# Two-layer transformer trunk with grouped attention, gated attention and feed-forward layers

A Trainium2 kernel in Tile, and a series of changes to it. Each change is traced through the code, then its result is given.

The kernel keeps 512 tokens of width 1024 in `h` as four blocks of 128 and runs two attention layers, each followed by a feed-forward layer whose products use sums of operand blocks. In most products each fp32 operand is split into a high and a low F32R part, which `mm3` multiplies into PSUM; the object `W` loads and splits weights ahead of their use. In the second attention, 32 units `(j, i)`, eight head pairs times four query blocks, pass through scores, exponent, normalisation, transpose and `f_pv` on passes of one loop over `n`. Tiles come from rotating tags (16 `t8`, 10 `t4`, 8 `t2` slots and 8 PSUM banks), and dependencies tracked per tile order the engines. `Final` adds the last normalised product to `h` and stores each block to the output.

## The inputs

The reference program's inputs, by name, type and shape:

~~~text
x: float32 [1, 512, 1024]
norm_gains: float32 [2, 4, 1024]
w_qkv_a: float32 [1, 1024, 2304]
w_o_a: float32 [1, 768, 1024]
w_q_b: float32 [1, 1024, 1024]
w_o_b: float32 [1, 1024, 1024]
kv_norm: float32 [1024]
w_kvf: float32 [1024, 2064]
b_f: float32 [16]
w_up: float32 [2, 1024, 5632]
conv_w: float32 [2, 3, 5632]
conv_b: float32 [2, 5632]
w_down: float32 [2, 2816, 1024]
~~~

## The kernel

This version passes the check below. Parts that the changes do not touch are left out, as marked.

~~~python
from contextlib import ExitStack
from itertools import chain
import concourse.bass as bass
import concourse.tile as tile
from concourse import mybir
from concourse.masks import make_identity
from concourse._compat import with_exitstack
F32 = mybir.dt.float32
F32R = mybir.dt.float32r
BF16 = mybir.dt.bfloat16
AF = mybir.ActivationFunctionType
ALU = mybir.AluOpType
D = 1024
T = 512
NB = 4
KD = D // 128
HD = 64
DFF = 2816
NF = DFF // 128
EPS = 1e-6
NEG = -1e30
BIG = 3.0e38
PAIRS = tuple(range(2, 20, 2))
ND = NF // 2
LAST = 3
# ... lines 26 to 39 left out
    def high(self, minus=False):
        if self.n_split < len(self.pieces):
            self.load(self.n_split + 1 + self.ahead_dma)
            raw, pair = self.raw.pop(self.n_split), self.new_pair()
            scales = self.scales.get(self.n_split)
            if scales is None:
                self.nc.scalar.copy(pair[:, 0], raw)
            else:
                for i, g in enumerate(scales):
                    s = slice(i * 1024 // len(scales), (i + 1) * 1024 // len(scales))
                    self.nc.scalar.activation(pair[:, 0, s], raw[:, s], AF.Identity, scale=g)
            self.half_done.append((raw, pair))
            if minus:
                self.minus()
# ... lines 54 to 56 left out
    def low(self):
        if self.half_done:
            raw, pair = self.half_done.pop()
            scales = self.scales.get(self.n_split)
            if scales is None:
                self.nc.vector.tensor_tensor(pair[:, 1], raw, pair[:, 0].bitcast(F32), ALU.subtract)
            else:
                for i, g in enumerate(scales):
                    s = slice(i * 1024 // len(scales), (i + 1) * 1024 // len(scales))
                    self.nc.vector.scalar_tensor_tensor(pair[:, 1, s], raw[:, s], g, pair[:, 0, s].bitcast(F32),
                                                        ALU.mult, ALU.subtract)
            self.ready[self.n_split] = (pair[:, 0], pair[:, 1])
            self.n_split += 1
# ... lines 70 to 74 left out
    def low_added(self):
        if self.half_done:
            raw, pair = self.half_done.pop()
            self.nc.gpsimd.dma_start(pair[:, 1], raw, accum_op=ALU.add)
            self.ready[self.n_split] = (pair[:, 0], pair[:, 1])
            self.n_split += 1
# ... lines 81 to 92 left out
def trunk_kernel(ctx, tc, x, norm_gains, w_qkv_a, w_o_a, w_q_b, w_o_b, kv_norm, w_kvf, b_f,
# ... lines 94 to 96 left out
    cst = ctx.enter_context(tc.tile_pool(name="cst", bufs=1))
    p8 = ctx.enter_context(tc.tile_pool(name="p8", bufs=16))
    p4 = ctx.enter_context(tc.tile_pool(name="p4", bufs=10))
    p2 = ctx.enter_context(tc.tile_pool(name="p2", bufs=8))
    sml = ctx.enter_context(tc.tile_pool(name="sml", bufs=6))
    psp = ctx.enter_context(tc.tile_pool(name="psp", bufs=8, space=bass.MemoryType.PSUM))
    def t8(shape, dt=F32, name="t8"):
        return p8.tile(shape, dt, tag="t8", name=name)
    def t4(shape, dt=F32, name="t4"):
        return p4.tile(shape, dt, tag="t4", name=name)
    def t2(shape, dt=F32, name="t2"):
        return p2.tile(shape, dt, tag="t2", name=name)
    def bank(shape, name="bank"):
        return psp.tile(shape, F32, tag="ps", name=name)
    def small(n, name):
        return sml.tile([128, n], F32, tag=name, name=name)
    xv, outv = x[0], out[0]
    def cols(w, k0, nk, c0, nc_):
        return w[k0 * 128:(k0 + nk) * 128, c0:c0 + nc_].rearrange("(k p) c -> p k c", p=128)
    wqkv = w_qkv_a[0]
    pieces = []
    def add(f):
        pieces.append(f)
    for g in range(3):
        for s in range(4):
            def f(raw, g=g, s=s):
                v = raw.rearrange("p (k t c) -> p k t c", k=2, t=2)
                src = wqkv.rearrange("(k p) (t c) -> p k t c", p=128, c=256)
# ... lines 125 to 135 left out
    def add_cols(w, c):
        add(lambda raw, c=c: [(raw.rearrange("p (k c) -> p k c", k=8), cols(w, 0, 8, c, 128))])
    def add_block(w, q, c):
        add(lambda raw, q=q, c=c: [(raw.rearrange("p (k c) -> p k c", k=4), cols(w, 4 * q, 4, c, 256))])
# ... lines 140 to 176 left out
    W = Weights(nc, new_raw, lambda: t8([128, 2, 1024], F32R, name="w"), pieces)
    ctx.enter_context(tc.manual_schedule())
    h = cst.tile([128, NB, D], F32, name="h")
    def load_x(b):
        sp.dma_start(h[:, b, :], xv[b * 128:(b + 1) * 128, :])
# ... lines 182 to 185 left out
    eps_t = cst.tile([128, 1], F32, name="eps_t")
    dve.memset(eps_t, EPS)
    g_row = sml.tile([8, 128], F32, tag="grow", name="g_row", bufs=1)
# ... lines 189 to 204 left out
    act.activation(sml.tile([128, 1], F32, tag="sd", name="warm"), eps_t, AF.Sqrt)
    ident = cst.tile([128, 128], F32, name="ident")
# ... lines 207 to 210 left out
    gcol0 = sml.tile([128, 8], F32, tag="gcol0", name="gcol0", bufs=1)
    dve.tensor_copy(gcol0, pg0)
    warm_up(5)
    def columns(*ks):
        return [gcol0[:, k:k + 1] for k in ks]
# ... lines 216 to 220 left out
    mask0 = cst.tile([128, 256], F32, name="mask0")
    mask2 = cst.tile([128, 128], F32, name="mask2")
# ... lines 223 to 227 left out
    same = cst.tile([128, 4], F32, name="same")
# ... lines 229 to 249 left out
    def by_half(gain):
        return [gain[:, s] for s in H2]
    class Mix:
        def __init__(self, gain):
            self.gain, self.st = gain, {}
        def half(self, b, n, hf, o):
            self.part(b, n, o, H2[hf], n == 1)
        def part(self, b, n, o, s, last):
            if n == 0:
                self.st[b] = (small(2, "ss"), t4([128, D], name="mix"), small(1, "sd"), small(1, "vr"))
            ss, m, sd, v = self.st[b]
            junk = t2([128, 512], BF16, name="junk")
            act.activation(junk[:, :s.stop - s.start], o, AF.Square, scale=1.0 / 32, accum_out=ss[:, n % 2:n % 2 + 1])
            if last:
                act.activation(sd, ss[:, n % 2:n % 2 + 1], AF.Sqrt, bias=v)
            elif n == 0:
                dve.tensor_scalar(v, ss[:, 0:1], EPS, None, ALU.add)
            else:
                dve.tensor_tensor(v, v, ss[:, n % 2:n % 2 + 1], ALU.add)
            dve.tensor_tensor(m[:, s], o, self.gain[:, s], ALU.mult)
        def add(self, b, parts=(slice(0, D),), done=None):
            _, m, sd, _ = self.st.pop(b)
            r = small(1, "rs")
            dve.reciprocal(r, sd)
            for s in parts:
                dve.scalar_tensor_tensor(h[:, b, s], m[:, s], r, h[:, b, s], ALU.mult, ALU.add)
                if done is not None:
                    done(s)
# ... lines 278 to 281 left out
    def transpose_in(b, xn, xT):
# ... lines 283 to 293 left out
        def plain(v):
            for t, pt in zip(v, pts):
                act.copy(t[:, :, s], pt)
        return plain
    def xs(xT, kc, s):
        return xT[0][kc // 4][:, kc % 4, s], xT[1][kc // 4][:, kc % 4, s]
# ... lines 300 to 304 left out
    ALL, LO, HI = slice(0, 512), slice(0, 256), slice(256, 512)
    class Proj:
# ... lines 307 to 309 left out
        def weight(self, kc):
            while len(self.w) <= kc:
                self.w[len(self.w)] = W.get()
            return self.w[kc]
        def step(self, kc, b, hf):
# ... lines 315 to 319 left out
            mm3(self.banks[b, hf], ah[:, s], al[:, s], w[0][:, H2[hf]], w[1][:, H2[hf]], kc == 0, kc == self.KC - 1)
        def both(self, kc, b):
            if (kc, b) not in self.done:
                self.done.add((kc, b))
                for hf in range(2):
                    self.step(kc, b, hf)
        def finish(self, bd, ahead, hook=None):
            n = self.KC - self.R
            if hook is None:
                for kc in range(n):
                    for b in range(NB):
                        self.both(kc, b)
                    self.w[kc] = None
            else:
                self.weight(n - 1)
                for b in range(NB):
                    if b == 2:
                        hook()
                    for kc in range(n):
                        self.both(kc, b)
            for b in range(NB):
                for hf in range(2):
                    for i in range(self.R):
                        if b == 0 and hf == 0:
                            W.ahead = ahead + self.R - i
                        self.step(n + i, b, hf)
                    bd.half(b, hf, hf, self.banks[b, hf])
            W.ahead = 4
    class Boundary:
        order = (0, 1, 2, 3)
        narrow = False
        def __init__(self, gain_mix, gain_next, name):
# ... lines 352 to 354 left out
        def half(self, i, n, hf, o):
            b = self.order[i]
            self.mix.half(b, n, hf, o)
            if n == 0:
                if i >= 2:
                    self.transpose(self.order[i - 2])
                if i >= 1:
                    self.norm(self.order[i - 1])
            else:
                self.mix.add(b)
# ... lines 365 to 367 left out
        def transpose(self, b):
            if self.xT is None:
                self.xT = new_xT(self.name)
            return transpose_in(b, self.xn.pop(b), self.xT)
    class SharedBoundary(Boundary):
        order = (2, 3, 0, 1)
        def __init__(self, gain_mix, gains, name):
            super().__init__(gain_mix, None, name)
            self.gains = gains
        def half(self, i, n, hf, o):
            b = self.order[i]
            self.mix.half(b, n, hf, o)
            if (i, n) == (3, 0):
                self.transpose(self.order[1], lambda: self.norm(self.order[2]))
            elif n == 0 and i >= 1:
                self.norm(self.order[i - 1])
            if n == 1:
                self.mix.add(b)
            if (i, n) == (2, 1):
                self.transpose(self.order[0])
        def norm(self, b):
            self.r[b] = rstd_h(b)
            self.xn[b] = xn = t4([128, D], name="xn")
            dve.tensor_scalar(xn, h[:, b, :], self.r[b], None, ALU.mult)
        def transpose(self, b, later=None):
            if self.xT is None:
                self.xT = new_xT(self.name)
                self.nT = [t8([128, 4, T], name=f"nT{i}") for i in range(2)]
            xn, s = self.xn.pop(b), slice(b * 128, b * 128 + 128)
            pts, xfs = [], []
            for i in range(2):
                pt = bank([128, 4, 128], name="xt_ps")
                for k in range(4):
                    pe.transpose(pt[:, k, :], xn[:, (4 * i + k) * 128:(4 * i + k + 1) * 128], ident)
                xf = t2([128, 4, 128], name="xf")
                dve.tensor_tensor(xf, pt, self.gains[:, 4 * i:4 * i + 4, None].to_broadcast([128, 4, 128]), ALU.mult)
                pts.append(pt)
                xfs.append(xf)
            for i, xf in enumerate(xfs):
                hi, lo = self.xT[0][i][:, :, s], self.xT[1][i][:, :, s]
                act.copy(hi, xf)
                dve.tensor_tensor(lo, xf, hi.bitcast(F32), ALU.subtract)
            if later is not None:
                later()
            for i, pt in enumerate(pts):
                act.copy(self.nT[i][:, :, s], pt)
        def second(self, xT, kc):
            n, g = self.nT[kc // 4][:, kc % 4, :], self.gains[:, 8 + kc:9 + kc]
            hi, lo = xs(xT, kc, ALL)
            act.activation(hi, n, AF.Identity, scale=g)
            dve.scalar_tensor_tensor(lo, n, g, hi.bitcast(F32), ALU.mult, ALU.subtract)
    class Final:
        order = (2, 3, 0, 1)
        narrow = True
        def __init__(self, gain_mix):
            self.mix = Mix(gain_mix)
        def out(self, b):
            self.mix.add(b, H2, lambda s: sp.dma_start(outv[b * 128:(b + 1) * 128, s], h[:, b, s]))
        def half(self, i, n, hf, o):
            self.mix.half(self.order[i], n, hf, o)
            if n and i != NB - 2:
                self.out(self.order[i])
        def part(self, b, n, o, c0):
            self.mix.part(b, n, o, slice(c0, c0 + o.shape[-1]), n == 2)
            if n == 0:
                self.out(self.order[NB - 2])
            if n == 2:
                self.out(b)
    def first_products(bd, n, begin):
        bd.norm(3)
        outs = [bank([128, T], name="first") for _ in range(n)]
        ws = []
        for i, o in enumerate(outs):
            ws.append(W.get())
            feat_mm(ws[i], bd.xT, o, LO)
            if i == 0:
                W.ahead, W.ahead_dma = 1, 2
                plain = bd.transpose(2)
            if i == 1:
                begin()
                v = [t8([128, 4, T], name=f"xsum{i}") for i in range(2)]
                plain(v)
            if i == 2:
                for t, hi, lo in zip(v, *bd.xT):
                    dve.tensor_tensor(t[:, :, LO], hi[:, :, LO].bitcast(F32), lo[:, :, LO].bitcast(F32), ALU.add)
                bd.transpose(3)(v)
        for w, o in zip(ws, outs):
            feat_mm(w, bd.xT, o, HI)
        return outs, v
    def load_conv(l):
        rows = t2([44, 4, 128], name="cv_rows")
        for j in range(3):
            sp.dma_start(rows[:, j, :], conv_w[l, j].rearrange("(c p) -> c p", p=128))
        sp.dma_start(rows[:, 3, :], conv_b[l].rearrange("(c p) -> c p", p=128))
        return rows
    def conv_columns(rows):
# ... lines 464 to 466 left out
        cp = sml.tile([128, 4, 44], F32, tag="conv", name="conv", bufs=1)
        dve.tensor_copy(cp, pc)
        return cp
    def down_sums(pairs, place, queue, lag, behind):
        live, n = [], len(pairs)
        for i in range(n + lag + behind):
            if i < n:
                l, j = pairs[i]
                a, b = place()
                live.append((a, b))
                r = w_down[l][j * 256:j * 256 + 256, :].rearrange("(c p) d -> c p d", p=128)
                sp.dma_start(a, r[0])
                sp.dma_start(b[:, 0:512], r[1, :, 512:1024])
                sp.dma_start(b[:, 512:1024], r[1, :, 0:512])
            if 0 <= i - lag < n:
                a, b = live[i - lag]
                dve.tensor_tensor(a[:, 0:512], a[:, 512:1024], a[:, 0:512], ALU.subtract)
                dve.tensor_tensor(a[:, 512:1024], b[:, 0:512], a[:, 512:1024], ALU.subtract)
                dve.tensor_tensor(b[:, 0:512], b[:, 0:512], a[:, 0:512], ALU.subtract)
                dve.tensor_tensor(b[:, 512:1024], b[:, 512:1024], b[:, 0:512], ALU.subtract)
            i -= lag + behind
            if i >= 0:
                l, j = pairs[i]
                for q, t in enumerate(live[i]):
                    queue.dma_start(dT[l][j, :, q * 1024:q * 1024 + 1024], t)
            yield
# ... lines 493 to 495 left out
    def in_two():
        return [t4([128, 1024], name="dsums") for _ in range(2)]
    def ffn(l, bd, cp, nxt, gain, ahead):
# ... lines 499 to 506 left out
        class Chunk:
# ... lines 508 to 519 left out
            def product(self):
                c = self.c
                if c - 1 in hc:
                    pool.dma_start(hD[c - 1], hc.pop(c - 1))
                hc[c] = t2([128, T], name="hc")
                dve.tensor_tensor(hc[c], self.bb[:, 0, :], self.bb[:, 1, :], ALU.mult)
                del self.bb
        xT = None
        XA, XB = [], []
# ... lines 529 to 542 left out
        def X(i):
            return xT[0][i], xT[1][i]
        class Pair:
            def __init__(self, c):
                self.c, self.t, self.f = c, {}, {}
            def take(self, *keys):
                self.f.update(zip(keys, W.take(len(keys))))
            def add(self, key, a, b, op, out=None):
                f = self.f
                f[key] = out if out is not None else t4([128, 1024], name="wsum")
                dve.tensor_tensor(f[key], f[a], f[b], op)
# ... lines 554 to 561 left out
            def high(self, key, added=False):
                self.t[key] = w = t8([128, 2, 1024], F32R, name="w")
                act.copy(w[:, 0], self.f[key])
                if added:
                    act.activation(w[:, 1], self.f[key], AF.Copy, scale=-1.0)
                    pool.dma_start(w[:, 1], self.f[key], accum_op=ALU.add)
            def low(self, key):
                w = self.t[key]
                dve.tensor_tensor(w[:, 1], self.f[key], w[:, 0].bitcast(F32), ALU.subtract)
            def prod(self, key, outs, x, s, start=False):
                w = self.t.pop(key).rearrange("p s (k c) -> p s k c", k=4)
                for i, o in enumerate(outs):
                    half_mm(o, w[:, :, :, i * 128:i * 128 + 128], x, s, start)
# ... lines 575 to 609 left out
            def sum_4(self):
                for i, (g, v) in enumerate(zip(self.G, self.V)):
                    dve.tensor_tensor(v[:, HI], g[:, HI], self.k7[:, i], ALU.add)
                del self.k7
# ... lines 614 to 617 left out
            def chunks(self):
                bb = []
                def room(i):
                    if not bb:
                        bb.append(t8([128, 2, 2, T], name="bb"))
                    return bb[0][:, i]
                return [Chunk(self.c + i, (self.G[i], self.V[i]), lambda i=i: room(i)) for i in range(2)]
        acts, one, two, raws, later2 = {}, {}, {}, {}, {}
        H = slice(0, 512), slice(512, 1024)
        a11, s1_, s3_, s2_ = (slice(i * 256, i * 256 + 256) for i in range(4))
        def pair_load(j):
            if j < ND:
                acts[j] = k = t8([128, 1024], name="dact")
                sp.dma_start(k[:, 0:512], hD[2 * j])
                sp.dma_start(k[:, s2_], hD[2 * j + 1, :, 256:512])
        def pair_sums(j):
            pair_load(j + 1)
            k = acts[j]
            dve.tensor_tensor(k[:, s3_], k[:, a11], k[:, s1_], ALU.subtract)
            dve.tensor_tensor(k[:, s1_], k[:, s1_], k[:, s2_], ALU.add)
            dve.tensor_tensor(k[:, s2_], k[:, s1_], k[:, a11], ALU.subtract)
            pool.dma_start(sD[j], k[:, s2_])
        def pair_highs(j):
            raws[j] = [*W.take(2), acts.pop(j)]
            one[j] = [t8([128, 2, 1024], F32R, name="w") for _ in range(3)]
            for w, r in zip(one[j], raws[j]):
                act.copy(w[:, 0], r)
        def pair_lows(j):
            raw = raws.pop(j)
            for w, r in ((one[j][i], raw[i]) for i in (0, 2, 1)):
                dve.tensor_tensor(w[:, 1], r, w[:, 0].bitcast(F32), ALU.subtract)
        def load_two(j):
            if j < ND:
                later2[j] = k, r4 = t4([128, 768], name="dact2"), t2([128, 512], name="dt4")
                sp.dma_start(k[:, 0:256], sD[j])
                sp.dma_start(k[:, 256:768], hD[2 * j + 1])
                sp.dma_start(r4, dT[l][j, :, 1536:2048])
        def pair_two(j):
            if j >= ND:
                return
            r1, = W.take(1)
            load_two(j + 1)
            k, r4 = later2.pop(j)
            w, ac = t8([128, 2, 1024], F32R, name="w"), t8([128, 2048], F32R, name="w")
            t4l = t2([128, 512], F32R, name="dt4l")
            act.copy(w[:, 0], r1)
            dve.tensor_tensor(k[:, 0:256], k[:, 256:512], k[:, 0:256], ALU.subtract)
            act.copy(ac[:, 1536:2048], r4)
            act.copy(ac[:, 0:768], k)
            dve.tensor_tensor(w[:, 1], r1, w[:, 0].bitcast(F32), ALU.subtract)
            dve.tensor_tensor(t4l, r4, ac[:, 1536:2048].bitcast(F32), ALU.subtract)
            dve.tensor_tensor(ac[:, 768:1536], k, ac[:, 0:768].bitcast(F32), ALU.subtract)
            av = ac[:, 0:1536].rearrange("p (s c) -> p s c", s=2)
            two[j] = (av[:, 0], av[:, 1]), (w[:, 0], w[:, 1]), (ac[:, 1536:2048], t4l)
        db = {}
        def product_of(o, a, q, w, c, bp, first=False):
            s = slice(q * 256 + bp * 128, q * 256 + bp * 128 + 128)
            mm3(o, a[0][:, s], a[1][:, s], w[0][:, c], w[1][:, c], first, False, True)
        def mul_one(j, bp):
            wa, wb, ac = [(t[:, 0], t[:, 1]) for t in one[j]]
            for key, q, w, c in (((bp, 0), 0, wa, H[0]), ((bp, 1), 3, wb, H[1]),
                                 ((bp + 2, 0), 2, wb, H[0]), ((bp + 2, 1), 1, wa, H[1])):
# ... lines 680 to 691 left out
        def p_11(j, bp, part=slice(0, 512)):
            product_of(db[bp, 0][:, part], two[j][0], 1, two[j][1], part, bp)
        def p_21(j, bp):
            product_of(db[bp + 2, 0], two[j][0], 2, two[j][2], H[0], bp)
# ... lines 696 to 703 left out
        def down(nxt, ahead):
# ... lines 705 to 721 left out
            for bp in range(2):
# ... lines 723 to 725 left out
                pair_two(bp + 2)
            one.clear()
            for bp in range(2):
                for j in range(2):
# ... lines 730 to 733 left out
            for j in range(2, ND - 2):
                for bp in range(2):
                    p_21(j, bp)
                if 2 <= j - 2 < ND - LAST - 2:
                    p_1(j - 2, 0)
                    p_1(j - 2, 1)
                    two.pop(j - 2)
                pair_two(j + 3)
            W.n_get += 3 * ND
            for i, b in enumerate(nxt.order):
                if ahead and i < 3:
                    W.split(W.n_split + 1)
                if b >= 2:
                    nxt.half(i, 0, 1, db[b, 1])
# ... lines 748 to 750 left out
                    for bp in range(2):
                        p_1(last[0] - 2 + i, bp)
                    if ahead and i == 1:
                        W.split(W.n_split + 1)
                    continue
                narrow = nxt.narrow and i == NB - 1
                for j in last:
                    p_11(j, b, slice(0, 256) if narrow else slice(0, 512))
# ... lines 759 to 771 left out
        def half_mm(o, w, x, s, start):
            for k in range(4):
                mm3(o, w[:, 0, k, :], w[:, 1, k, :], x[0][:, k, s], x[1][:, k, s], start and k == 0, k == 3, True)
        def up(w, o, kcs):
            wh, wl = (t.rearrange("p (k c) -> p k c", k=8) for t in w)
# ... lines 777 to 785 left out
        xT = bd.xT
        sums = sums_in(v)
        del v
        W.ahead_dma = 3
# ... lines 790 to 794 left out
        p.high("S3")
        next(sums)
        p.s2()
        next(sums)
        next(sums)
        p.high("S2")
        p.low("S3")
        next(sums)
        done.tap(0)
        p.high("A22", True)
# ... lines 805 to 941 left out
    st0 = sml.tile([128, 4, 8], F32, tag="st0", name="st0", bufs=1)
    st = sml.tile([128, 3, 4, 8], F32, tag="st", name="st", bufs=1)
    xT = new_xT("xa")
    xP = new_xT("xp")
    rt = sml.tile([128, 2, 4], F32, tag="rt", name="rt", bufs=1)
# ... lines 947 to 953 left out
    def factors_out():
        pool.dma_start(rd.rearrange("(b p) -> p b", p=128), rt[:, 0])
    def factors_in():
        pool.dma_start(rt[:, 1], rd.rearrange("(l r) -> l r", r=4))
    def factor(g, b):
        return rt[:, min(g, 1), b:b + 1]
    def by_fourth(a, spec="p k (l r) -> p k r l"):
        return a.rearrange(spec, r=4)
# ... lines 962 to 968 left out
    def ax(g, b, kc):
        return xs(xP if g else xT, kc, slice(b * 128, b * 128 + 128))
    qks, qkT, PT, V = {}, {}, {}, {}
    def qk_post(g, b, o):
# ... lines 973 to 984 left out
        pool.tensor_tensor(qk[:, :, 0:16], tu[:, 0], tu[:, 1], ALU.add)
    def qk_transpose(g, b):
        qk = qks[g][:, b].rearrange("p a d -> p (a d)")
        o = bank([128, 4, 128], name="qkT_ps")
# ... lines 989 to 993 left out
    P = {}
    def softmax(g, b, hd, s, mask, p):
        keep = st[:, g, b] if g else st0[:, b]
        dve.tensor_tensor_reduce(p, s, mask, -0.125, BIG, ALU.add, ALU.min, keep[:, hd:hd + 1])
        act.activation(p, p, AF.Exp, bias=keep[:, hd:hd + 1], scale=-1.0, accum_out=keep[:, 4 + hd:5 + hd])
    def scores(g, b):
        q = qkT[g]
        k0 = 0 if b else 1
# ... lines 1002 to 1007 left out
        for hh in range(2):
            o = banks[hh]
            P[g, b, hh] = p = t2([128, 2, 256], name="p")
            for pr in range(2):
                softmax(g, b, 2 * pr + hh, o[:, pr, k0 * 128:], mask0[:, k0 * 128:], p[:, pr, k0 * 128:])
    def score_row(g):
        q, banks = qkT[g], {}
        for c in (0, 2):
# ... lines 1016 to 1023 left out
        for b in range(4):
            P[g, b, 0] = p = t2([128, 4, 128], name="p")
            for hh in range(2):
                for pr in range(2):
                    softmax(g, b, 2 * pr + hh, banks[b // 2 * 2, hh][:, b % 2, pr, :],
                            mask0[:, 128:256] if g == 1 else mask2, p[:, 2 * hh + pr, :])
    def p_transpose(g, b):
        if b == 0:
            PT[g] = [t8([128, 4, 4, 128], name=f"PT{g}_{i}") for i in range(2 if g == 0 else 1)]
# ... lines 1033 to 1045 left out
    def stat_out():
        sp.dma_start(sd.rearrange("(b p) c -> p b c", p=128), st0)
    def stat_in():
        sp.dma_start(st[:, 0], sd.rearrange("(l r) c -> l r c", r=4))
    fac = {}
    def factors():
        m, l = st[:, :, :, 0:4], st[:, :, :, 4:8]
        mn = sml.tile([128, 4, 4], F32, tag="f_mn", name="f_mn", bufs=1)
        f = sml.tile([128, 3, 4, 4], F32, tag="f_f", name="f_f", bufs=1)
        w = sml.tile([128, 3, 4, 4], F32, tag="f_w", name="f_w", bufs=1)
# ... lines 1056 to 1069 left out
    def spread(g, copy):
        copy(fac[g], fac_src[0][:, g, :, :, None].to_broadcast([128, 4, 4, HD]))
# ... lines 1072 to 1091 left out
    OT = {}
# ... lines 1093 to 1097 left out
    def weigh(g, pr):
        t = ow[g, pr].rearrange("p (l r) -> p r l", r=4)
        dve.tensor_tensor(t, t, fbs.pop((g, pr)), ALU.mult)
    def combine(g, pr):
        t = ow.pop((g, pr))
        if pr == 0:
            OT[g] = t8([128, 2, 2, T], F32R, name=f"OT{g}")
        act.copy(OT[g][:, 0, pr, :], t)
        dve.tensor_tensor(OT[g][:, 1, pr, :], t, OT[g][:, 0, pr, :].bitcast(F32), ALU.subtract)
    def v_proj0(between):
        banks = []
        ws = [[t.rearrange("p (k c) -> p k c", k=4) for t in W.get()] for _ in range(2)]
        for b in range(4):
            if b % 2 == 0:
                banks.append(bank([128, 2, 256], name="v_ps"))
            for kc in range(KD):
                wh, wl = ws[kc // 4]
                ah, al = ax(0, b, kc)
                mm3(banks[b // 2][:, b % 2, :], ah, al, wh[:, kc % 4, :], wl[:, kc % 4, :],
                    kc == 0, kc == KD - 1)
            if b == 1:
                V[0] = t4([128, 4, 256], name="V0")
            if b % 2:
                for i in range(2):
                    act.activation(V[0][:, b - 1 + i, :], banks[b // 2][:, i], AF.Identity, scale=factor(0, b - 1 + i))
                for f in between[b // 2]:
                    f()
    def later(f, *a):
        return lambda: f(*a)
    L = later
# ... lines 1128 to 1137 left out
    def high0(b, pts, i):
        act.copy(xT[0][i][:, :, b * 128:b * 128 + 128], pts[i])
# ... lines 1140 to 1203 left out
    qk_post(0, 3, qk_banks[3])
    sums = down_sums([(1, 6), (1, 7)], in_two, sp, 1, 3)
    next(sums)
    reorder((2, 3), (0,), pool.tensor_copy)
    factors_in()
    def wide_proj(g, name, post, between):
        banks = [bank([128, T], name=name) for _ in range(4)]
        for s in range(4):
            w = W.get()
            wh, wl = (t.rearrange("p (k c) -> p k c", k=2) for t in w)
            for b in range(4):
                for k in range(2):
                    kc = 2 * s + k
                    ah, al = ax(g, b, kc)
                    mm3(banks[b], ah, al, wh[:, k, :], wl[:, k, :], kc == 0, kc == KD - 1)
                if s == 3:
                    post(g, b, banks[b])
            for f in between[s]:
                f()
            if (name, s) != ("v_ps", 2):
                next(down0, None)
    def v_post(g, b, o):
        if b == 0:
            for i in (1, 2):
                V[i] = t4([128, 4, 256], name=f"V{i}")
        act.activation(V[1][:, b, :], o[:, 0:256], AF.Identity, scale=factor(1, b))
        dve.tensor_scalar(V[2][:, b, :], o[:, 256:512], factor(2, b), None, ALU.mult)
    down0 = down_sums([*[(0, j) for j in range(ND)], (1, 8)], in_one, sp, 1, 1)
    v_proj0([[L(reorder, (2, 3), (1,), act.copy), L(qk_transpose, 0, 0), L(qk_transpose, 0, 1), L(next, down0)],
             [L(scores, 0, 0), L(scores, 0, 1), L(qk_transpose, 0, 2), L(qk_transpose, 0, 3), L(next, sums), L(next, down0)]])
    wide_proj(1, "qk_ps", qk_post, [
        [L(p_transpose, 0, 0), L(p_transpose, 0, 1)],
        [L(scores, 0, 2), L(scores, 0, 3), L(next, sums)],
        [L(p_transpose, 0, 2), L(next, sums)],
        [stat_out, L(p_transpose, 0, 3), L(next, sums)]])
    wide_proj(2, "qk_ps", qk_post, [
        [L(qk_transpose, 1, 0), L(qk_transpose, 1, 1), L(next, sums)],
        [L(qk_transpose, 1, 2), L(qk_transpose, 1, 3)],
        [L(score_row, 1)],
        [L(p_transpose, 1, 0), L(p_transpose, 1, 1), stat_in]])
    W.ahead = 3
    wide_proj(1, "v_ps", v_post, [
        [L(qk_transpose, 2, 0), L(qk_transpose, 2, 1), L(p_transpose, 1, 2)],
        [L(qk_transpose, 2, 2), L(qk_transpose, 2, 3), L(p_transpose, 1, 3), L(score_row, 2)],
        [factors],
        [L(p_transpose, 2, 0), L(p_transpose, 2, 1), L(p_transpose, 2, 2), L(p_transpose, 2, 3),
         L(weights_of, 0, 0), L(weights_of, 0, 1), L(spread, 1, act.copy), L(spread, 2, dve.tensor_copy),
         L(next, down0, None)]])
    pv(0, 0)
    pv(0, 1)
    weigh(0, 0)
    pv(1, 0)
    weigh(0, 1)
    pv(1, 1)
    combine(0, 0)
    pv(2, 0)
    pv(2, 1)
    for g, pr, done in ((1, 0, (0, 1)), (1, 1, (1, 0)), (2, 0, (1, 1)), (2, 1, None)):
        weights_of(g, pr)
        weigh(g, pr)
        if done:
            combine(*done)
    rows = load_conv(0)
    grow = t2([16, 128], name="g_rows")
    sp.dma_start(grow[0:8, :], kv_norm.rearrange("(k p) -> k p", p=128))
    sp.dma_start(grow[8:16, :], norm_gains[1, 0].rearrange("(k p) -> k p", p=128))
    gcol = sml.tile([128, 16], F32, tag="gcol", name="gcol", bufs=1)
# ... lines 1271 to 1282 left out
    wfp = sml.tile([128, 8, 48], F32R, tag="wfp", name="wfp", bufs=1)
# ... lines 1284 to 1286 left out
    bfc = sml.tile([16, 1], F32, tag="bfc", name="bfc", bufs=1)
# ... lines 1288 to 1307 left out
    def gates():
# ... lines 1309 to 1319 left out
        dve.tensor_scalar(u, z, -1.0, None, ALU.mult)
        dve.tensor_tensor(u, u, z, ALU.min)
        act.activation(e, u, AF.Exp)
        yield
        dve.tensor_scalar(u, e, 1.0, None, ALU.add)
        dve.scalar_tensor_tensor(e, u, -1.0, e, ALU.add, ALU.subtract)
        dve.tensor_scalar(z, z, 0.0, None, ALU.min)
        lg = t2([16, T], name="lg")
        act.activation(lg, u, AF.Ln)
# ... lines 1329 to 1345 left out
    def value_weight():
        return [t.rearrange("p (k c) -> p k c", k=2) for t in W.get()]
# ... lines 1348 to 1351 left out
    down1 = down_sums([(1, j) for j in range(6)], in_two, pool, 1, 0)
    first, second = bd2.order[:2], bd2.order[2:]
    gate = gates()
    banks = {b: bank([128, 512], name="v_ps") for b in bd2.order}
    wv = []
    W.ahead = 1
    for sp_, b in [(sp_, b) for b in bd2.order for sp_ in (0, 2)]:
        if len(wv) < 4:
            wv += [value_weight(), value_weight()]
        for s in (sp_, sp_ + 1):
# ... lines 1362 to 1367 left out
        if b in second:
            W.split(min(W.n_split + 1, W.n_get + W.ahead))
            if sp_ == 2:
                for bb in (first[second.index(b)], b):
                    keep_values(0, bb, banks[bb])
    del wv
    next(down1)
    cks = {}
    def load_ck(j):
# ... lines 1377 to 1382 left out
    def q_part(j, i):
        if j >= 8:
            return
        if i == 0:
            qps[j] = (bank([128, T], name="q_ps"), [t.rearrange("p (k c) -> p k c", k=8) for t in W.get()])
        o, (wh, wl) = qps[j]
        for kc in (2 * i, 2 * i + 1):
            bh, bl = xs(xTq, kc, ALL)
            mm3(o, wh[:, kc, :], wl[:, kc, :], bh, bl, kc == 0, kc == KD - 1)
    def q_high(j):
        if j >= 8:
            return
        o = qps[j][0]
        qT[j] = t = t8([128, 2, 2, T], F32R, name="qst")
        for hh in range(2):
            own, _ = halves(hh)
            act.copy(t[own, 0, hh], o[own])
    def q_low(j):
        if j >= 8:
            return
        o, t = qps.pop(j)[0], qT[j]
        queue = sp if j else pool
        for c in (slice(0, 256), slice(256, T)) if j == 1 else (ALL,):
# ... lines 1406 to 1412 left out
    for c in range(8):
        keys(c)
        for kc in range(2 * c, min(2 * c + 2, KD)):
            if kc % 4 == 0:
                for part, name in zip(xTq, ("xqh", "xql")):
                    part.append(t8([128, 4, T], F32R, name=f"{name}{kc // 4}"))
            bd2.second(xTq, kc)
        if 1 <= c <= 5:
            next(gate)
        if c in (0, 1):
            next(down1)
        if c == 6:
            sp.dma_start(cd, c8)
# ... lines 1426 to 1428 left out
    cq = sml.tile([128, 4, 16], F32, tag="cq", name="cq", bufs=1)
    dve.tensor_copy(cq, cqp)
    banks = [bank([128, 512], name="v_ps") for _ in range(4)]
    for s in range(4):
        values(banks, value_weight(), s, range(4))
        next(down1, None)
        if s == 0:
            W.ahead = 2
# ... lines 1437 to 1449 left out
    def f_bias(j, i):
        n = (i + 1) * 128
        bias = t4([128, 2, T], name="bias")
        for hh in range(2):
            hd = 2 * j + hh
            pool.tensor_scalar(bias[:, hh, :n], cks[j][:, hh, :n], -1.0, cq[:, i, hd:hd + 1], ALU.mult, ALU.add)
        pool.affine_select(bias[:, :, n - 128:n], bias[:, :, n - 128:n], pattern=[[0, 2], [-1, 128]],
                           compare_op=ALU.is_ge, fill=NEG, base=0, channel_multiplier=1)
        bia[j, i] = bias
    def f_scores(j, i):
        n = (i + 1) * 128
        nn = max(n, 256)
        if i < 2:
            o = bank([128, 2, 256], name="s_ps")
            s = [o[:, hh] for hh in range(2)]
        else:
            s = [bank([128, T], name="s_ps") for _ in range(2)]
        for hh in range(2):
            hd = 2 * j + hh
            k = kst[hd // 4][:, hd % 4, :nn]
            for m in range(2):
                pe.matmul(s[hh][:, :nn], qT[j][:, m, hh, i * 128:(i + 1) * 128], k, start=m == 0, stop=m == 1)
        return s
    def f_exp(j, i, s):
        n = (i + 1) * 128
        bias = bia.pop((j, i))
        p = t4([128, 2, T], name="prob")
        nm, ls = small(2, "nm"), small(2, "ls")
        for hh in range(2):
            dve.tensor_tensor_reduce(p[:, hh, :n], s[hh][:, :n], bias[:, hh, :n], -0.125, BIG, ALU.add, ALU.min,
                                     nm[:, hh:hh + 1])
            act.activation(p[:, hh, :n], p[:, hh, :n], AF.Exp, bias=nm[:, hh:hh + 1], scale=-1.0,
                           accum_out=ls[:, hh:hh + 1])
        prob[j, i] = (p, ls)
    def f_norm(j, i):
        n = (i + 1) * 128
        p, ls = prob[j, i]
        rl = small(2, "rl")
        dve.reciprocal(rl, ls)
        for hh in range(2):
            dve.tensor_scalar(p[:, hh, :n], p[:, hh, :n], rl[:, hh:hh + 1], None, ALU.mult)
    pT = {}
    def f_transpose(j, i):
        p, _ = prob.pop((j, i))
        for hh in range(2):
            if i >= 2 or hh == 0:
                o = bank([128, 4, 128], name="pT_ps")
                t = t2([128, 4, 128], name="pT")
            k0 = (i + 1) * hh if i < 2 else 0
            for k in range(i + 1):
                pe.transpose(o[:, k0 + k, :], p[:, hh, k * 128:(k + 1) * 128], ident)
            if i >= 2 or hh == 1:
                act.copy(t[:, :k0 + i + 1], o[:, :k0 + i + 1])
            pT[j, i, hh] = t[:, k0:k0 + i + 1]
    ops = {}
    OTb = {}
    def f_pv(j, i):
        if i == 0:
            ops[j] = bank([128, T], name="o_ps")
        o = ops[j]
        for k in range(i + 1):
            for hh in range(2):
                hd = 2 * j + hh
                pe.matmul(o[64 * hh:64 * hh + 64, i * 128:(i + 1) * 128],
                          Vt[hd // 8][:, k, (hd % 8) * 64:(hd % 8) * 64 + 64], pT[j, i, hh][:, k, :],
                          start=k == 0, stop=k == i)
        del pT[j, i, 0], pT[j, i, 1]
    def f_out_high(j):
        o = ops[j]
        if j % 2 == 0:
            OTb[j // 2] = t8([128, 2, 2, T], F32R, name=f"OTb{j // 2}")
        t = OTb[j // 2]
        act.copy(t[:, 0, j % 2, :], o)
    def f_out_low(j):
        o, t = ops.pop(j), OTb[j // 2]
        dve.tensor_tensor(t[:, 1, j % 2, :], o, t[:, 0, j % 2, :].bitcast(F32), ALU.subtract)
    units = [(j, i) for j in range(8) for i in range(4)]
    po = Proj(8, 4, lambda kc: (OTb[kc // 2][:, 0, kc % 2, :], OTb[kc // 2][:, 1, kc % 2, :]))
    wo = W.n_get + 7
    fill = [(kc, b) for b in range(2) for kc in range(4)]
    W.ahead, W.ahead_dma = 1, 1
    for i in range(3):
        q_part(1, i)
        if i == 0:
            W.split(W.n_get + 1)
    f_bias(0, 0)
    N = len(units)
    pv_next = 0
    down1 = down_sums([(1, 9), (1, 10)], in_one, pool, 2, 0)
    for n in range(N + 3):
        live = n < N
        if live:
            j, i = units[n]
            if i == 0 and j + 1 < 8:
                load_ck(j + 1)
            if (j, i) == (6, 0):
                W.ahead_dma = 2
                W.load(W.n_split + 3)
            s = f_scores(j, i)
        if 1 <= n <= N:
            f_norm(*units[n - 1])
        if n == N:
            f_out_low(n // 4 - 2)
        if live:
            f_exp(j, i, s)
            if i == 0 and j >= 2:
                f_out_low(j - 2)
            if n + 1 < N:
                f_bias(*units[n + 1])
            if i == 1:
                q_low(j + 1)
            if i == 2 and 2 <= j < 6:
                W.minus()
                W.low_added()
            if i == 2 and j < 2 or (j, i) == (6, 0) or (j, i) >= (6, 2):
                W.low()
            q_part(j + 1 + (i > 0), (i + 3) % 4)
            if (j, i) in ((7, 1), (7, 2)):
                next(down1)
        if n % 4 == 3 or n == N + 2:
            while pv_next < (n - 3 if n < N else N):
                ju, iu = units[pv_next]
                pv_next += 1
                f_pv(ju, iu)
                if iu == 3:
                    f_out_high(ju)
        if 2 <= n < N + 2:
            f_transpose(*units[n - 2])
        if N - 6 <= n < N + 2:
            po.both(*fill[n - N + 6])
        if live and i == 0:
            q_high(j + 1)
        if live and (i == (j < 2) or (j, i) == (5, 3) if j < 6
                     else (j, i) >= (6, 1) and W.n_split < wo + 4):
            W.high()
    for _ in range(2):
        next(down1)
    f_out_low(7)
    W.ahead, W.ahead_dma = 4, 2
    cp = conv_columns(load_conv(1))
    bd = Boundary(load_gain(norm_gains[1, 1], "gain11"), load_gain(norm_gains[1, 2], "gain12"), "xc")
    po.finish(bd, 4)
    ffn(1, bd, cp, Final(None), norm_gains[1, 3], 0)
_INS = ["x", "norm_gains", "w_qkv_a", "w_o_a", "w_q_b", "w_o_b", "kv_norm", "w_kvf", "b_f",
        "w_up", "conv_w", "conv_b", "w_down"]
_OUTS = [((1, 512, 1024), "float32")]
def _rope_table():
    import numpy as np
    inv = np.float32(500000.0) ** (-np.arange(0, 16, 2, dtype=np.float32) / np.float32(16))
    ang = np.arange(T, dtype=np.float32)[:, None] * inv.astype(np.float32)[None, :]
    c, s = np.cos(ang), np.sin(ang)
    t = np.concatenate([c, c, -s, s], axis=1).astype(np.float32)
    n = np.arange(T)
    g1 = n.reshape(128, 4).T.reshape(-1)
    return np.ascontiguousarray(t[np.concatenate([n, g1])].reshape(8, 128, 32).transpose(1, 0, 2))
def kernel(**inputs):
    import numpy as _np
    import concourse.bacc as _bacc
    import concourse.tile as _tile
    from concourse import mybir as _mybir
    from concourse.bass_utils import run_bass_kernel_spmd as _run
# ... lines 1611 to 1613 left out
    for name, a in vals:
        arrays[f"in_{name}_dram"] = a
        args.append(nc.dram_tensor(f"in_{name}_dram", a.shape, _mybir.dt.from_np(a.dtype), kind="ExternalInput").ap())
    for i, (shape, dtype) in enumerate(_OUTS):
        dt = _mybir.dt.from_np(_np.dtype(dtype))
        args.append(nc.dram_tensor(f"out_{i}_dram", shape, dt, kind="ExternalOutput").ap())
# ... lines 1620 to 1624 left out
~~~

## The check

Each version is built for the chip and then run in the instruction-level simulator with its race detector on. The run must end, and the outputs must be finite and agree with the reference within bounds. A version can fail by a data race (a PSUM bank conflict among them), a semaphore race, a deadlock, NaN or inf, wrong values, a read of memory that it has not written, or a refusal by the build. The simulator fills memory that was never written with NaN and refuses most reads of bytes that still belong to an earlier tile. Tile gives a tile its slot at its first write; tiles of one tag take their slots in the order in which the code first writes them, while other ready work may be reordered; a deadlock over slots is found when the kernel is built.

## Change 1, to the kernel above

~~~diff
--- before.py
+++ after.py
@@ -425,12 +425,10 @@
             self.mix.add(b, H2, lambda s: sp.dma_start(outv[b * 128:(b + 1) * 128, s], h[:, b, s]))
         def half(self, i, n, hf, o):
             self.mix.half(self.order[i], n, hf, o)
-            if n and i != NB - 2:
+            if n:
                 self.out(self.order[i])
         def part(self, b, n, o, c0):
             self.mix.part(b, n, o, slice(c0, c0 + o.shape[-1]), n == 2)
-            if n == 0:
-                self.out(self.order[NB - 2])
             if n == 2:
                 self.out(b)
     def first_products(bd, n, begin):
~~~

The change makes `Final.half` call `out` for every block as soon as its second half has been mixed, and drops the call that `Final.part` made for `order[NB - 2]` at `n == 0`. Two things are to be checked: whether `Mix.add` pops each block's `st` entry exactly once, and whether `sd` and both halves of `m` for `order[NB - 2]` are written before `out` reads them.

`Mix.part` makes `self.st[b]` at `n == 0`, and `Mix.add` starts with `self.st.pop(b)`. `Final.order` is (2, 3, 0, 1), so `order[NB - 2]` is block 0. The test `if n:` now sends i = 0, 1 and 2 to `out` at n = 1. The narrow block, i = 3, reaches `self.out(b)` in `part` at `n == 2`. The other call for block 0 is gone, so each of the four entries is popped once, in the same block order.

`self.mix.half(self.order[i], n, hf, o)` stands above the call of `out`. At n = 1 `last` is true, so it issues the `Sqrt` into `sd` and then `dve.tensor_tensor(m[:, s], o, self.gain[:, s], ALU.mult)` for the second half of `m`. The n = 0 call had written the other half and `v`, the bias of that `Sqrt`. `add` reads `sd` in `dve.reciprocal` and `m` in `dve.scalar_tensor_tensor`, all traced after those writers, so the tile dependencies make them wait. Block 0's `mix` tile is also read for the last time before block 1 needs one, so no slot is held longer.

Verdict: it passes the check.

Result: the version passed the check.

## Change 2, to the kernel above

~~~diff
--- before.py
+++ after.py
@@ -429,8 +429,6 @@
                 self.out(self.order[i])
         def part(self, b, n, o, c0):
             self.mix.part(b, n, o, slice(c0, c0 + o.shape[-1]), n == 2)
-            if n == 0:
-                self.out(self.order[NB - 2])
             if n == 2:
                 self.out(b)
     def first_products(bd, n, begin):
@@ -643,8 +641,7 @@
             for w, r in zip(one[j], raws[j]):
                 act.copy(w[:, 0], r)
         def pair_lows(j):
-            raw = raws.pop(j)
-            for w, r in ((one[j][i], raw[i]) for i in (0, 2, 1)):
+            for w, r in zip(one[j], raws.pop(j)):
                 dve.tensor_tensor(w[:, 1], r, w[:, 0].bitcast(F32), ALU.subtract)
         def load_two(j):
             if j < ND:
@@ -1548,12 +1545,8 @@
             s = f_scores(j, i)
         if 1 <= n <= N:
             f_norm(*units[n - 1])
-        if n == N:
-            f_out_low(n // 4 - 2)
         if live:
             f_exp(j, i, s)
-            if i == 0 and j >= 2:
-                f_out_low(j - 2)
             if n + 1 < N:
                 f_bias(*units[n + 1])
             if i == 1:
@@ -1563,20 +1556,22 @@
                 W.low_added()
             if i == 2 and j < 2 or (j, i) == (6, 0) or (j, i) >= (6, 2):
                 W.low()
+            if i == 3 and j:
+                f_out_low(j - 1)
             q_part(j + 1 + (i > 0), (i + 3) % 4)
             if (j, i) in ((7, 1), (7, 2)):
                 next(down1)
-        if n % 4 == 3 or n == N + 2:
-            while pv_next < (n - 3 if n < N else N):
+        if 2 <= n < N + 2:
+            f_transpose(*units[n - 2])
+        if n == N - 6:
+            po.both(*fill[0])
+        if n % 4 == 2:
+            while pv_next < n - 2:
                 ju, iu = units[pv_next]
                 pv_next += 1
                 f_pv(ju, iu)
                 if iu == 3:
                     f_out_high(ju)
-        if 2 <= n < N + 2:
-            f_transpose(*units[n - 2])
-        if N - 6 <= n < N + 2:
-            po.both(*fill[n - N + 6])
         if live and i == 0:
             q_high(j + 1)
         if live and (i == (j < 2) or (j, i) == (5, 3) if j < 6
~~~

The change drops a call of `out` from `Final.part`, puts the three subtractions of `pair_lows` in list order, and retimes `f_pv`, `f_transpose`, `f_out_low` and `po.both` in the unit loop. Two things are to be checked: whether each `f_out_low(j)` follows `f_out_high(j)` under the new timing, and whether every block in `Final.order` reaches `out` exactly once.

With N = 32, the bound `n - 2` on passes with `n % 4 == 2` runs units 4j to 4j+3 at n = 4j+6, where `f_out_high(j)` follows `f_pv` of `(j, 3)`. Their transposes ran at n = 4j+2 to 4j+5. `f_out_low(j - 1)` at `i == 3` puts `f_out_low(j)` at n = 4j+7 for j = 0 to 6. For j = 7 the high part is made at n = 34 and the low part after the loop. This order holds. The new order in `pair_lows` only permutes three subtractions on separate tiles.

`Final.order` is (2, 3, 0, 1) and `NB - 2` is 2. `half` still tests `if n and i != NB - 2`, which sends blocks 2 and 3 to `out` and excludes i = 2, block 0. In `part` only `self.out(b)` at `n == 2` is left, and the narrow block there is `order[3]`, block 1. The deleted call was the one that passed block 0.

The store of `outv` stands only inside `out`. Rows 0 to 127, all 1024 columns, are therefore never written, and the check reads the simulator's NaN fill there.

Verdict: it produces NaN or inf.

Result: the version produced NaN or inf.

~~~text
output 0 (1, 512, 1024): relative error nan (under 2e-2 is asked for); farthest at (0, 0, 0): nan for 0.24260354042053223; 131072 of 524288 elements are not finite
~~~

## Change 3, to the kernel above

~~~diff
--- before.py
+++ after.py
@@ -1548,12 +1548,8 @@
             s = f_scores(j, i)
         if 1 <= n <= N:
             f_norm(*units[n - 1])
-        if n == N:
-            f_out_low(n // 4 - 2)
         if live:
             f_exp(j, i, s)
-            if i == 0 and j >= 2:
-                f_out_low(j - 2)
             if n + 1 < N:
                 f_bias(*units[n + 1])
             if i == 1:
~~~

The change removes from the unit loop the two calls of `f_out_low`, at `n == N` and at `i == 0` with `j >= 2`, and keeps `f_out_low(7)` after it. Two things are to be checked: whether the `o_ps` bank of each `ops[j]` is released in time for later `ps` tiles, and whether `t[:, 1, j % 2, :]` of `OTb` is written for every `j` before `po` reads it.

`ops[j]` is first written by `f_pv(j, 0)`, and for j = 0 to 6 its remaining reader is `act.copy(t[:, 0, j % 2, :], o)` in `f_out_high(j)`, on the same pass n = 4j+7. Without `f_out_low(j)` the bank's last access for j = 0 to 6 is that copy. The entry left in the dictionary `ops` adds no access, so the bank is free sooner than before, and the eight `ps` slots are not strained.

`t[:, 1, j % 2, :]` of `OTb` has one writer, the `dve.tensor_tensor` in `f_out_low`. The only call left is `f_out_low(7)`, after the loop, which fills one quarter of `OTb[3]`. `po` was made with a function that returns `OTb[kc // 2][:, 0, kc % 2, :]` and `OTb[kc // 2][:, 1, kc % 2, :]`, and `step` hands both to `mm3` as `ah` and `al`.

With N = 32, `po.both(*fill[0])` runs at n = 26 with kc = 0 and b = 0. Its `al` is the low part for j = 0 in `OTb[0]`, which nothing has written. Those bytes of the `t8` slot still belong to an earlier tile, so the simulator refuses the read; a chip would multiply stale data.

Verdict: it reads memory that it has not written, or goes out of bounds.

Result: the version read memory that it had not written, or went out of bounds.

~~~text
RuntimeError: Attempt to read data for sbuf tensor OTb0_6761 (id: 743) accessed memory that's potentially conflicting with
  - qst_6364 (line 104, id: 683)
~~~
